# A change to a kernel

A Trainium2 kernel in raw Bass. Each change is traced through the code before it is run; then its result is given, and at the end why.

## The inputs

From the reference program:

~~~python
D_MODEL = 1024
BATCH = 1
SEQ = 256
DEPTH = 2
GRID_W = 64
N_MEM = 256
EPS = 1e-6
POOL_WIDTH = D_MODEL // 2
POOL_GROUPS = 4
POOL_GROUP_W = POOL_WIDTH // POOL_GROUPS
POOL_WINDOWS = (2, 4, 8, 16)
MLA_HEADS = 8
MLA_NOPE = 64
MLA_ROPE = 32
MLA_V = 64
MLA_QK = MLA_NOPE + MLA_ROPE
Q_LORA = D_MODEL // 4
KV_LORA = D_MODEL // 8
ROPE_THETA = 10000.0
Q_BLOCK = 128
W_IN_EVEN = POOL_WIDTH + Q_LORA + KV_LORA + MLA_ROPE
MIX_EVEN = POOL_WIDTH + MLA_HEADS * MLA_V
NA_HEADS = 16
NA_HEAD_DIM = 64
NA_KH = 8
NA_KW = 16
NA_WIDTH = NA_HEADS * NA_HEAD_DIM
MEM_HEADS = 4
MEM_HEAD_DIM = D_MODEL // MEM_HEADS
D_FF = 4 * D_MODEL
N_A = DEPTH // 2
N_B = DEPTH - N_A
D_FF_2 = 2816
D_RNN = 1280
N_GATE_BLOCKS = 5
GATE_BW = D_RNN // N_GATE_BLOCKS
CONV_WIDTH = 4
LRU_C = 8.0
N_HEADS = 16
HEAD_DIM = D_MODEL // N_HEADS
DILATION_PAIRS = ((128, 1), (512, 4), (2048, 16))
N_GROUPS = len(DILATION_PAIRS)
DEEPNORM_ALPHA = float((2 * DEPTH) ** 0.25)
LN_EPS = 1e-5
NEG_INF = -1e30
def setup_inputs(seed=0):
    out = dict(first_inputs(seed))
    for name, value in second_inputs(seed + 1).items():
        if name != "x":
            out[name + "_2"] = value
    return out
def setup_inputs(seed=0):
    import zlib
    import numpy as np
    out = dict(_drawn_inputs(seed))
    spreads = {}
    factors = {'mix_norm_g': 3.968,
     'xattn_norm_g': 8.0,
     'mem_q_g': 8.0,
     'mem_tok_norm_g': 8.0,
     'mem_k_g': 8.0,
     'pool_scale': 4.604,
     'q_lora_g': 8.0,
     'kv_lora_g': 8.0,
     'mla_q_g': 8.0,
     'mla_k_g': 8.0,
     'na_q_g': 8.0,
     'na_k_g': 8.0,
     'na_rpb': 5.233,
     'rg_conv_b_2': 5.529,
     'rg_gate_b_2': 45.699}
    for name, (base, spread) in spreads.items():
        noise = np.random.default_rng([zlib.crc32(name.encode()), seed]).standard_normal(out[name].shape)
        drawn = base * np.exp(spread * noise) if base else spread * noise
        out[name] = __import__('jax').numpy.asarray(drawn.astype(out[name].dtype))
    for name, factor in factors.items():
        out[name] = (out[name] * factor).astype(out[name].dtype)
    return out
~~~

## The kernel

This version passes the check below. Parts that the changes do not touch are left out, as marked.

~~~python
from contextlib import ExitStack
import numpy as np
import concourse.bass as bass
from concourse import mybir
F32 = mybir.dt.float32
F32R = mybir.dt.float32r
ALU = mybir.AluOpType
ACT = mybir.ActivationFunctionType
AX = mybir.AxisListType
P = 128
S = 256
D = 1024
DC = D // P
D_FF = 4096
MEM_HEADS = 4
MLA_HEADS, MLA_NOPE, MLA_ROPE, MLA_QK, MLA_V = 8, 64, 32, 96, 64
NA_HEADS = 16
GRID_W, GRID_H = 64, S // 64
NA_KH, NA_KW = 8, 16
# ... lines 20 to 23 left out
RC = 1280 // P
DILATIONS = (1, 4, 16)
REACH = 128
HEADS = 16
ALPHA = float(4 ** 0.25)
FIRST_MEAN = 6
GELU_A, GELU_B = float(np.sqrt(2 / np.pi) * 0.044715), 1 / 0.044715
NEG = -1e30
RING = 4
SLOT = 11 * P
TRI = 3 * P
STREAM = [("mem_k", 8, 1024, 8), ("mem_v", 8, 1024, 4), ("in_t", 4, 1024, 4), ("in_pool", 4, 1024, 2),
# ... lines 36 to 51 left out
def starts(table, col=1):
    at, out = 0, {}
    for row in table:
        out[row[0]] = at
        at += row[col]
    return out
UNIT0 = starts(STREAM)
ACC0 = starts(STREAM, 3)
# ... lines 60 to 63 left out
RMS = ["mt", "mix0", "xa0", "ff0", "mix1", "xa1", "ff1"]
INPUTS = RMS + ["b2", "ln0", "ln1", "ln2", "ln3", "ln4"]
IN0 = {name: DC * n for n, name in enumerate(INPUTS)}
# ... lines 67 to 73 stand in the diff
PCOL = starts(PARAMS := [
    ("mix0", 8), ("mix1", 8), ("xa0", 8), ("xa1", 8), ("ff0", 8), ("ff1", 8), ("mt", 8), ("mq0", 2),
# ... lines 76 to 82 stand in the diff
    def __init__(self, base, i=0, per=0):
        self.base, self.i, self.per = base, i, per
# ... lines 85 to 94 left out
def turns(eng, n, size, first=0, last=0):
    assert n % size == 0
    g = n // size
    first, last = min(first, g), min(last, max(g - first, 0))
# ... lines 99 to 109 left out
def build(nc, dram, out):
    ctx = ExitStack()
    with ctx:
        def sb(name, shape, dt=F32):
            return ctx.enter_context(nc.sbuf_tensor(name, shape, dt))
        def sem(name):
            return ctx.enter_context(nc.semaphore(name))
# ... lines 117 to 121 left out
        spare = sb("spare", [P, DC, S])
# ... lines 123 to 126 left out
        big = sb("big", [P, 40, S])
        scr = sb("scr", [P, 2304])
        par = sb("par", [P, NPARAM])
        con = sb("con", [P, NCONST])
        tiny = sb("tiny", [P, 84])
        pt = ctx.enter_context(nc.psum_tensor("pt", [P, 8, 512], F32))
        def chunks(t, k, n):
# ... lines 134 to 140 stand in the diff
        sin = con[0:MLA_QK, CCOL["sin"]:CCOL["sin"] + S]
        pool_a = chunks(spare, 0, 8).rearrange("p (s g t) -> p s g t", s=2, g=4)
        dist = chunks(spare, 0, 8)[:, 0:3 * TRI].rearrange("p (g k) -> p g k", g=3)
# ... lines 144 to 149 stand in the diff
        act_c = [scr[:, 1024:1280], scr[:, 1280:1536]]
        sums = [scr[:, 0:1152], scr[:, 1152:2304]]
        na_bias = [scr[:, 1024:1536], scr[:, 1536:2048]]
        na_sums = [scr[:, 0:512], scr[:, 512:1024]]
        eps, lneps = tiny[:, 0:1], tiny[:, 1:2]
# ... lines 155 to 164 left out
        def gain(name, k=0, n=1, rows=P):
            return par[0:rows, PCOL[name] + k:PCOL[name] + k + n]
        loaded = sem("loaded")
        more_loaded = sem("more_loaded")
# ... lines 169 to 177 left out
        acc_free = sem("acc_free")
# ... lines 179 to 188 left out
        step0 = sem("step0")
        hsq_ready = sem("hsq_ready")
# ... lines 191 to 196 stand in the diff
        scores_ready = sem("scores_ready")
        bias_masked = sem("bias_masked")
# ... lines 199 to 256 left out
        def _(pe):
# ... lines 258 to 261 left out
            def project(name, kc, src, wait_src=None, after=None, each=None, within=None, first_k=0):
# ... lines 263 to 287 left out
                for k, i in turns(pe, m_n, size, first=1, last=1):
                    for j in range(size):
# ... lines 290 to 296 left out
                        for h in range(upm):
                            u = Pos(u0 + (k + j) * upm + h, i, size * upm)
                            pe.wait_ge(lo_split, u(1))
                            for kk in range(kpu):
# ... lines 301 to 304 left out
                                mm = three(o, w_hi[:, u.slot(), w], w_lo[:, u.slot(), w],
                                           s_hi[:, first_k + kq, :], s_lo[:, first_k + kq, :],
                                           kq == 0, kq == kc - 1)
                            mm.then_inc(unit_used, 1)
# ... lines 309 to 312 left out
                        if each and k + j > 0:
                            each(Pos(k + j - 1, i, size))
            def from_in(name):
# ... lines 316 to 322 stand in the diff
                    for q in range(4):
                        u = u0 + 4 * n + q
                        pe.wait_ge(lo_split, u + 1)
                        for kk in range(2):
                            k = 2 * q + kk
                            w = slice(kk * 512, kk * 512 + 512)
                            for t in range(2):
                                ts = slice(t * P, t * P + P)
                                o = pt[:, 2 * n + t, :]
                                nc.tensor.matmul(o, in_hi[:, k, ts], w_hi[:, u % RING, w],
                                                 start=(k == 0), stop=False)
                                nc.tensor.matmul(o, in_lo[:, k, ts], w_hi[:, u % RING, w],
                                                 start=False, stop=False)
# ... lines 336 to 341 stand in the diff
                    pe.wait_ge(sq_ready, DC * n + k + 1)
                    mm = nc.tensor.matmul(pt[:, 4, 0:S], ones, y[:, k, :], start=(k == 0), stop=(k == DC - 1))
                mm.then_inc(stat_ready, 1)
            def columns_of_rstd(name, nth):
                pe.wait_ge(rstd_ready, RMS.index(name) + 1)
# ... lines 347 to 352 stand in the diff
                    pe.wait_ge(hsq_ready, n0 + g + 1)
                    if g >= 2:
                        pe.wait_ge(hroot_ready, n0 + g - 1)
                    o = pt[0:rows, 6 + g % 2, :]
                    q = chunks(y, 2 * (g % 2), 2)[0:rows]
                    if split:
                        mm = nc.tensor.matmul(o, mat, q, start=True, stop=True)
                    else:
# ... lines 361 to 369 stand in the diff
                        if name not in BIAS0 and s >= 4:
                            pe.wait_ge(exp_ready, h0 + s - 3)
                        score(s).then_inc(scores_ready, 1)
                    if 2 <= s < heads + 2:
                        h = s - 2
                        pe.wait_ge(probs_ready, h0 + h + 1)
                        if h0 + h:
                            pe.wait_ge(turned_copied, h0 + h)
                        turn(h).then_inc(probs_turned, 1)
                    if s >= 3:
                        h = s - 3
                        pe.wait_ge(turned_copied, h0 + h + 1)
                        if h >= 2:
                            pe.wait_ge(act_ready, ACT0[name] + h - 1)
                        value(h).then_inc(heads_out, 1)
            def scores_of(q, k, parts, banks=4):
                def go(h):
                    for t in range(2):
                        for n in range(parts):
                            mm = nc.tensor.matmul(pt[:, h % banks, t * S:t * S + S], q(h, n)[:, t * P:t * P + P],
                                                  k(h, n), start=(n == 0), stop=(n == parts - 1))
                    return mm
                return go
            def turn_full(h):
                pr = probs(h).rearrange("p (t k) -> p t k", t=2)
                for kt in range(2):
                    for t in range(2):
                        mm = nc.tensor.transpose(pt[:, 6, kt * S + t * P:kt * S + t * P + P],
                                                 pr[:, t, kt * P:kt * P + P], ident)
                return mm
            def value_64(v, width):
                def go(h):
                    r = 64 * (h % 2)
                    for kt in range(2):
                        at = kt * width + h * 64
                        mm = nc.tensor.matmul(pt[r:r + 64, 7, 0:S], v[:, at:at + 64],
                                              probs_t(h)[:, kt * S:kt * S + S],
                                              start=(kt == 0), stop=(kt == 1))
                    return mm
                return go
# ... lines 410 to 433 left out
            for g in range(4):
                mm = nc.tensor.matmul(pt[:, 2 + g // 2, (g % 2) * S:(g % 2) * S + S],
# ... lines 436 to 438 left out
            for h in range(MLA_HEADS):
                u, m = UNIT0["uq"] + h // 4, ACC0["uq"] + h
                pe.wait_ge(lo_split, u + 1)
                if h >= 4:
                    pe.wait_ge(acc_free, m - 3)
                for k in range(2):
                    w = slice(k * 384 + (h % 4) * 96, k * 384 + (h % 4) * 96 + 96)
                    mm = three(pt[0:MLA_QK, h % 4, 0:S], w_hi[:, u % RING, w], w_lo[:, u % RING, w],
                               act_hi[:, 8 + k, :], act_lo[:, 8 + k, :], k == 0, k == 1)
                mm.then_inc(uq_done, 1)
            u, m = UNIT0["ukv"], ACC0["ukv"]
            pe.wait_ge(lo_split, u + 1)
            pe.wait_ge(acc_free, m)
# ... lines 452 to 455 left out
            for t in range(2):
                ts = slice(t * P, t * P + P)
                o = pt[:, 4 + t, :]
                nc.tensor.matmul(o, act_hi[:, 10, ts], w_hi[:, u % RING, 512:1024], start=True, stop=False)
# ... lines 460 to 474 stand in the diff
            project("out_e", 8, acts, lambda k: (act_ready, ACT0["mla"] + (0 if k < 4 else pair(k - 4))))
            def memory_attention(l):
                project(f"mq{l}", 8, ins, from_in(f"xa{l}"), after=lambda: stats(f"xa{l}"))
                head_sums(f"mq{l}", 4, ones, P, False)
                pe.wait_ge(head_normed, NORM0[f"mq{l}"] + 4)
                mem_v = chunks(big, 32, 8)
                def value(h):
                    for n in range(2):
                        for kt in range(2):
                            at = kt * 1024 + h * 256 + n * P
                            mm = nc.tensor.matmul(pt[:, 7 - 2 * (h % 2), n * S:n * S + S], mem_v[:, at:at + P],
# ... lines 486 to 492 left out
            def mlp(l):
                for h in range(2):
                    project(f"ff1_{l}{h}", 8, ins, from_in(f"ff{l}") if h == 0 else None,
                            after=(lambda: stats(f"ff{l}")) if h == 0 else None)
# ... lines 497 to 512 stand in the diff
            def square_sum(n, k):
                pe.wait_ge(lnsq_ready, DC * n + k + 1)
                return nc.tensor.matmul(pt[:, 5, 0:S], ones, spare[:, k, :], start=(k == 0), stop=(k == DC - 1))
            def into_layer_norm(name, kc, wait_src, n, first_k=0):
# ... lines 517 to 519 left out
                def each(m):
                    if m.base < FIRST_MEAN:
                        pe.wait_ge(acc_free, m.shift(m0)(1))
                        mm = nc.tensor.matmul(pt[:, 4, 0:S], ones, y[:, m(), :], start=(m.base == 0),
                                              stop=(m.base == FIRST_MEAN - 1))
                        if m.base == FIRST_MEAN - 1:
                            mm.then_inc(mean_ready, 1)
                def within():
                    for k in range(early):
                        square_sum(n, k)
                project(name, kc, acts, wait_src, each=each, within=within if two else None, first_k=first_k)
                for k in range(early, FIRST_MEAN):
                    square_sum(n, k)
                for k in range(FIRST_MEAN, DC):
                    mm = square_sum(n, k)
                    mm = nc.tensor.matmul(pt[:, 6, 0:S], ones, y[:, k, :], start=(k == FIRST_MEAN),
# ... lines 536 to 585 left out
        def _(act):
            links = [0]
            def link(ins):
                links[0] += 1
                ins.then_inc(act_step, 1)
                act.wait_ge(act_step, links[0])
# ... lines 592 to 599 left out
            def units(name, upm=1, after=None):
                n = UNITS[name]
                size = 4 if n % 4 == 0 else n
                for k, i in turns(act, n, size, last=1):
                    for j in range(size):
                        split(Pos(UNIT0[name] + k + j + RING, i, size))
                        if after and j % upm == upm - 1:
                            after(Pos((k + j) // upm, i, size // upm))
            def prepare(name, src, scaled=True):
                for k in range(DC):
                    if name not in ("mt", "mix0"):
                        act.wait_ge(acc_free, ACC0[PRODUCER[name]] + k + 1)
                    nc.scalar.activation(in_hi[:, k, :], src[:, k, :], ACT.Copy,
                                         scale=gain(name, k) if scaled else 1.0).then_inc(in_hi_ready, 1)
# ... lines 614 to 617 left out
            def root_at(name, at=2):
                def go(m):
                    if m.base == at and isinstance(m.i, int):
                        rms_root(name)
                return go
            def head_squares(name, groups, at, rows, cols, width, ready):
                n0 = NORM0[name]
                for g in range(groups + 1):
                    if g < groups:
                        act.wait_ge(acc_free, ready(g))
                        if g >= 2:
                            act.wait_ge(hsum_ready, n0 + g - 1)
                        nc.scalar.activation(chunks(y, 2 * (g % 2), 2)[0:rows], chunks(big, at + 2 * g, 2)[0:rows],
                                             ACT.Square).then_inc(hsq_ready, 1)
                    if g >= 1:
                        q = g - 1
                        act.wait_ge(hsum_ready, n0 + q + 1)
                        if q >= 2:
# ... lines 636 to 641 stand in the diff
                    if s <= heads:
                        h = s - 1
                        act.wait_ge(max_ready, h0 + h + 1)
                        if bias_load and h + 2 < heads:
# ... lines 646 to 661 left out
            def exps_plain(h):
                for t in range(2):
                    e = nc.scalar.activation(probs(h)[:, t * S:t * S + S], pt[:, h % 4, t * S:t * S + S], ACT.Exp,
                                             bias=nmax[h % 2][:, t:t + 1], accum_out=esum[h % 2][:, t:t + 1])
# ... lines 666 to 696 left out
            act.wait_ge(acc_free, ACC0["in_t"] + 3)
            nc.scalar.activation(chunks(big, 8, 3), chunks(big, 4, 3), ACT.Square).then_inc(hsq_ready, 1)
            n = NORM0["lat"]
            act.wait_ge(hsum_ready, n + 1)
            act.wait_ge(head_normed, n)
            nc.scalar.activation(hroot[0][:, 0:S], pt[:, 6, 0:S], ACT.Sqrt, bias=eps, scale=1.0 / 256)
            nc.scalar.activation(hroot[0][:, S:2 * S], pt[:, 6, S:2 * S], ACT.Sqrt, bias=eps,
                                 scale=1.0 / 128).then_inc(hroot_ready, 1)
            act.wait_ge(head_normed, n + 1)
# ... lines 706 to 708 left out
            for g in range(4):
                nc.scalar.activation(act_hi[:, g, :], pt[:, 2 + g // 2, (g % 2) * S:(g % 2) * S + S], ACT.Copy,
                                     scale=gain("ps", g)).then_inc(act_hi_ready, 1)
            for h in range(MLA_HEADS):
                act.wait_ge(uq_done, h + 1)
                if h == 0:
# ... lines 715 to 720 stand in the diff
                e = nc.scalar.activation(big[0:64, 12 + h, :], pt[r:r + 64, h // 2, 0:S], ACT.Copy)
                if h % 2:
                    e.then_inc(acc_free, 1)
            act.wait_ge(ukv_done, 5)
            act.wait_ge(pool_step, MLA_HEADS)
            for t in range(2):
                nc.scalar.activation(chunks(big, 20, 4)[:, t * 512:t * 512 + 512], pt[:, 4 + t, :], ACT.Copy
                                     ).then_inc(acc_free, 1)
            for u in range(3):
# ... lines 730 to 736 stand in the diff
                    return pt[r:r + 64, 7, 0:S], act_hi[r:r + 64, c, :], act_lo[r:r + 64, c, :]
                return go
            def out_mem(h):
                return pt[:, 7 - 2 * (h % 2), :], chunks(act_hi, 2 * h, 2), chunks(act_lo, 2 * h, 2)
# ... lines 741 to 748 left out
            def mlp(l):
                prepare(f"ff{l}", x)
                for h in range(2):
                    m0, root_m = ACC0[f"ff1_{l}{h}"], root_at(f"ff{l}", 2)
                    def relu_hi(m):
                        act.wait_ge(acc_free, m.shift(m0)(1))
# ... lines 755 to 773 left out
                        split(Pos(u0 + 4 + k + j + RING, i, 4))
                        after(Pos(4 + k + j, i, 4))
# ... lines 776 to 785 stand in the diff
                for t in range(2):
                    for r2 in range(2):
                        r = 2 * t + r2
# ... lines 789 to 795 stand in the diff
            units("out_o")
            memory_attention(1)
            mlp(1)
            def ln_squares(n):
                def after(m):
                    if isinstance(m.i, int) and m.base >= DC - 2:
                        for k in range(DC - 1) if m.base == DC - 2 else [DC - 1]:
                            act.wait_ge(centred, DC * n + k + 1)
                            nc.scalar.activation(spare[:, k, :], y[:, k, :], ACT.Square).then_inc(lnsq_ready, 1)
                return after
            def layer_norm(n, last=False):
                act.wait_ge(var_done, n + 1)
                nc.scalar.activation(root, root, ACT.Sqrt, bias=lneps).then_inc(ln_root, 1)
# ... lines 809 to 888 left out
        def _(dve):
            v = nc.vector
            links = [0]
            def link(ins):
                links[0] += 1
                ins.then_inc(dve_step, 1)
                dve.wait_ge(dve_step, links[0])
# ... lines 896 to 902 left out
            def units(name, upm=1, before=None, after=None, last_split=True):
                n, u0 = UNITS[name], UNIT0[name]
                size = 4 if n % 4 == 0 else n
                for k, i in turns(dve, n, size, last=1):
                    for j in range(size):
                        m = Pos((k + j) // upm, i, size // upm)
                        ends = j % upm == upm - 1
                        if before and ends:
                            dve.wait_ge(unit_used, Pos(u0 + k + j, i, size)(1))
                            before(m)
                        split(Pos(u0 + k + j + RING, i, size))
                        if after and ends:
                            if not before:
                                dve.wait_ge(unit_used, Pos(u0 + k + j, i, size)(1))
                            after(m)
# ... lines 918 to 927 left out
            def rms_reciprocal(name):
                n = RMS.index(name)
                dve.wait_ge(root_ready, n + 1)
                v.reciprocal(rstd, root).then_inc(rstd_ready, 1)
                dve.wait_ge(rstd_ready, n + 1)
            def scaled_to(t, at, name, base=0):
                def go(m):
                    if m.base == 0 and name:
                        rms_reciprocal(name)
                    v.tensor_tensor(t[:, Pos(at + m.base, m.i, m.per)(), :], pt[:, m.base % 4, 0:S], rstd,
                                    ALU.mult).then_inc(acc_free, 1)
                return go
            def add_to_x(name, nb=4):
                def go(m):
                    v.tensor_tensor(x[:, m(), :], x[:, m(), :], pt[:, m.base % nb, 0:S], ALU.add
                                    ).then_inc(acc_free, 1)
                return go
# ... lines 945 to 951 stand in the diff
                        split(Pos(u0 + 4 * n + q + RING))
                    dve.wait_ge(unit_used, u0 + 4 * n + 4)
                    for t in range(2):
                        at = t * width + n * 512
                        if scaled:
                            e = v.tensor_scalar(dest[:, at:at + 512], pt[:, 2 * n + t, :], rcol[:, t:t + 1], None,
                                                ALU.mult)
# ... lines 959 to 964 stand in the diff
                    dve.wait_ge(hroot_ready, n0 + g + 1)
                    r = hroot[g % 2][0:rows]
                    gains = gain_of(g)
                    if len(gains) == 2:
                        link(v.reciprocal(r[:, 0:S], r[:, 0:S]))
                        for c in range(2):
                            o = big[:, at + 2 * g + c, :]
                            e = v.scalar_tensor_tensor(out=o, in0=o, scalar=gains[c], in1=r[:, 0:S],
                                                       op0=ALU.mult, op1=ALU.mult)
                    else:
                        link(v.reciprocal(r, r))
                        o = chunks(big, at + 2 * g, 2)[0:rows]
# ... lines 977 to 985 stand in the diff
                        link(v.reciprocal(rsum[h % 2], esum[h % 2]))
                        norms(h).then_inc(probs_ready, 1)
                    if s < heads:
                        dve.wait_ge(scores_ready, h0 + s + 1)
                        maxes(s).then_inc(max_ready, 1)
                    if s >= 4:
                        h = s - 4
                        dve.wait_ge(act_hi_ready, ACT0[name] + h + 1)
                        o, hi, lo = out_of(h)
                        v.tensor_tensor(lo, o, hi.bitcast(F32), ALU.subtract).then_inc(act_ready, 1)
            def norms_full(h):
# ... lines 997 to 1003 left out
            def maxes_na(h):
# ... lines 1005 to 1028 left out
            v.tensor_scalar(gain("mq0", 0, 4), gain("mq0", 0, 4), 1.0 / 16, None, ALU.mult)
            v.tensor_scalar(gain("mlaq"), gain("mlaq"), float(MLA_QK ** -0.5), None, ALU.mult)
            v.tensor_scalar(gain("naq"), gain("naq"), 0.125, None, ALU.mult)
# ... lines 1032 to 1049 left out
            units("mem_k", after=scaled_to(big, 24, "mt"))
            columns("mt", 1)
# ... lines 1052 to 1057 stand in the diff
                    lat(m)
                else:
                    v.tensor_tensor(big[:, 20, :], pt[:, 3, 0:S], rstd, ALU.mult).then_inc(acc_free, 1)
            units("in_t", after=in_after)
# ... lines 1062 to 1065 left out
            v.tensor_copy(chunks(y, 2, 2), pt[:, 1, :]).then_inc(pool_read, 1)
# ... lines 1067 to 1069 left out
            for k in range(3):
                v.scalar_tensor_tensor(out=big[:, 8 + k, :], in0=big[:, 4 + k, :],
# ... lines 1072 to 1074 left out
                                       ).then_inc(*((head_normed, 1) if k == 2 else (dve_step, 1)))
            links[0] += 2
            for k in range(3):
                dve.wait_ge(act_hi_ready, ACT0["lat"] + k + 1)
# ... lines 1079 to 1081 left out
            for g in range(4):
                v.scalar_tensor_tensor(out=act_lo[:, g, :], in0=pt[:, 2 + g // 2, (g % 2) * S:(g % 2) * S + S],
                                       scalar=gain("ps", g), in1=act_hi[:, g, :].bitcast(F32),
# ... lines 1085 to 1102 stand in the diff
                    return pt[r:r + 64, 7, 0:S], act_hi[r:r + 64, c, :], act_lo[r:r + 64, c, :]
                return go
            def out_mem(h):
                return pt[:, 7 - 2 * (h % 2), :], chunks(act_hi, 2 * h, 2), chunks(act_lo, 2 * h, 2)
# ... lines 1107 to 1142 left out
            mlp(0)
            prepare("mix1", x)
# ... lines 1145 to 1153 stand in the diff
            def into_y(n, nb=4):
                def centre(k):
                    v.scalar_tensor_tensor(out=y[:, k, :], in0=pt[:, 4, 0:S], scalar=-1.0 / (FIRST_MEAN * P),
                                           in1=y[:, k, :], op0=ALU.mult, op1=ALU.add).then_inc(centred, 1)
                def go(m):
                    v.scalar_tensor_tensor(out=y[:, m(), :], in0=x[:, m(), :], scalar=ALPHA,
                                           in1=pt[:, m.base % nb, 0:S], op0=ALU.mult, op1=ALU.add
                                           ).then_inc(acc_free, 1)
                    if isinstance(m.i, int) and m.base == DC - 2:
                        dve.wait_ge(mean_ready, n + 1)
                        for k in range(DC - 1):
                            if k == DC - 2:
                                dve.wait_ge(acc_free, LN_ACC[n] + DC - 1)
                            centre(k)
                    if isinstance(m.i, int) and m.base == DC - 1:
                        dve.wait_ge(acc_free, LN_ACC[n] + DC)
# ... lines 1170 to 1293 left out
        def _(pool):
            g_ = nc.gpsimd
            def squares(name, src):
                n = RMS.index(name)
                for k in range(DC):
                    if name not in ("mt", "mix0"):
                        pool.wait_ge(acc_free, ACC0[PRODUCER[name]] + k + 1)
                    if name == "mix0" and k == 0:
                        pool.wait_ge(hsum_ready, 4)
                    g_.tensor_tensor(y[:, k, :], src[:, k, :], src[:, k, :], ALU.mult).then_inc(sq_ready, 1)
            pool.wait_ge(loaded, 32)
            squares("mt", spare)
            pool.wait_ge(more_loaded, 32)
            squares("mix0", x)
# ... lines 1308 to 1313 stand in the diff
                q0 = [(0, 0), (0, 1), (1, 0), (1, 1)].index((l, h)) * 16
                for k, i in turns(pool, 16, 4):
                    for j in range(4):
# ... lines 1317 to 1319 left out
                        g_.tensor_tensor(sq, r, r, ALU.mult).then_inc(sq_tmp, 1)
# ... lines 1321 to 1323 left out
            def lru_lo(p):
                pool.wait_ge(act_hi_ready, ACT0["lru"] + p + 1)
                g_.tensor_tensor(chunks(act_lo, RC + 2 * p, 2), chunks(big, 2 * p, 2),
                                 chunks(act_hi, RC + 2 * p, 2).bitcast(F32), ALU.subtract).then_inc(act_ready, 1)
# ... lines 1328 to 1390 left out
def stationary(w, units_per_chunk=1):
# ... lines 1392 to 1399 left out
def vectors(*parts):
    return np.concatenate([p.reshape(-1, P) for p in parts]).T
def constants():
# ... lines 1403 to 1409 stand in the diff
        c[MLA_NOPE + d, CCOL["rot"] + MLA_NOPE + half + d] = 1
    col = np.arange(GRID_W)
    c0 = np.clip(col - NA_KW // 2, 0, GRID_W - NA_KW)
    window = (col[None] >= c0[:, None]) & (col[None] < c0[:, None] + NA_KW)
    c[:, CCOL["namask"]:CCOL["namask"] + GRID_W] = np.tile(np.where(window, 0, NEG), (2, 1))
    freqs = (np.float32(10000.0) ** (-np.arange(half, dtype=np.float32) / half)).astype(np.float32)
    ang = (np.arange(S, dtype=np.float32)[:, None] * freqs[None]).astype(np.float32)
    cos, sin = c[:, CCOL["cos"]:CCOL["cos"] + S], c[:, CCOL["sin"]:CCOL["sin"] + S]
    cos[:MLA_NOPE] = 1
    cos[MLA_NOPE:MLA_QK] = np.tile(np.cos(ang).T, (2, 1))
    sin[MLA_NOPE:MLA_QK] = np.tile(np.sin(ang).T, (2, 1))
# ... lines 1421 to 1439 left out
    rows = rpb[:, NA_KH - GRID_H:NA_KH + GRID_H - 1]
    for c in range(GRID_W):
        c0 = min(max(c - NA_KW // 2, 0), GRID_W - NA_KW)
        at = c0 - c + NA_KW - 1
# ... lines 1444 to 1500 left out
    got = r.results[0]["out_0"]
    return np.ascontiguousarray(got.transpose(2, 1, 0).reshape(1, S, D))
~~~

## The check

Each version is built for the chip and then run in the instruction-level simulator with its race detector on. The run must end, and the outputs must be finite and agree with the reference within bounds. A version can fail by a data race, a semaphore race, a deadlock, NaN or inf, wrong values, a read of memory that it has not written, or a refusal by the build. The simulator fills memory that was never written with NaN and refuses most reads of bytes that still belong to an earlier tile. The race detector takes semaphore waits and drains, with what follows from them, as order. Queue order serves between TensorE's matmuls and transposes, except in the row-tile case below; on another engine it does not order a compute instruction's write after an earlier compute instruction's read, whatever the distance. It also counts as data races, when nothing orders them, two engines on one PSUM bank and 32-partition quadrant, reads included; two matmuls from different row tiles of one tiling mode into one bank and quadrant; and two Pool instructions in which different Q7 cores both read or both write the same 16 partitions, the cores being counted from each operand's start partition. A wait on an engine's compute instruction covers its earlier compute instructions. Most reads of SBUF or PSUM bytes last written under another tensor's name are refused, padding included.

## Change 1, to the kernel above

~~~diff
--- before.py
+++ after.py
@@ -67,7 +67,11 @@
 ACT0 = starts([("lat", 3), ("pool", 4), ("mla", 8), ("mem0", 4), ("ff1_00", 16), ("ff1_01", 16), ("na", 16),
                ("mem1", 4), ("ff1_10", 16), ("ff1_11", 16), ("fi00", FC), ("conv", RC), ("lru", RC // 2),
                ("fi01", FC), ("fi10", FC), ("dil", 16), ("fi11", FC)])
-NORM0 = starts([("mem_k", 4), ("lat", 1), ("mla", 8), ("mq0", 4), ("na", 8), ("mq1", 4)])
+NORM0 = starts([("mem_k", 4), ("lat", 1), ("mq0", 4), ("mq1", 4)])
+VEC0 = starts([("mla", 16), ("na", 16)])
+ONCE = {"mla": 1, "na": 2}
+PAIR0 = starts([("mla", 8), ("na", 8)])
+PAIRS = [g + 4 * side for g in range(4) for side in range(2)]
 HEAD0 = starts([("mla", 8), ("mem0", 4), ("na", 16), ("mem1", 4), ("dil", 16)])
 BIAS0 = {"na": 0, "dil": 16}
 LN_ACC = [ACC0[name] for name in ("fo00", "rg_out", "fo01", "fo10", "do", "fo11")]
@@ -76,7 +80,7 @@
     ("mq1", 2), ("mk", 2), ("cq", 2), ("ckv", 1), ("ps", 4), ("mlaq", 1), ("mlak", 1), ("naq", 1),
     ("nak", 1), ("lng", 48), ("lnb", 48), ("cw", 40), ("cb", 10), ("gb", 20), ("lam", 10), ("poolw", 512)])
 NPARAM = sum(n for _, n in PARAMS)
-CCOL = starts(CONSTS := [("ident", 128), ("ones", 128), ("block", 128), ("rot", 96), ("namask", 64),
+CCOL = starts(CONSTS := [("ident", 128), ("ones", 128), ("pick2", 62), ("pick1", 31), ("rot", 96), ("namask", 64),
                          ("cos", 256), ("sin", 256)])
 NCONST = sum(n for _, n in CONSTS)
 class Pos:
@@ -134,7 +138,10 @@
             return t[:, k:k + n, :].rearrange("p k s -> p (k s)")
         ident = con[:, CCOL["ident"]:CCOL["ident"] + P]
         ones = con[:, CCOL["ones"]:CCOL["ones"] + P]
-        block = con[:, CCOL["block"]:CCOL["block"] + P]
+        def pick(name, c):
+            n = HEADS * 2 if name == "na" else 2 * MLA_HEADS
+            col = CCOL["pick2"] + 2 * (HEADS - 1 - c) if name == "na" else CCOL["pick1"] + n - 1 - c
+            return con[0:P if name == "na" else MLA_QK, col:col + n]
         rot = con[0:MLA_QK, CCOL["rot"]:CCOL["rot"] + MLA_QK]
         namask = con[:, CCOL["namask"]:CCOL["namask"] + GRID_W]
         cos = con[0:MLA_QK, CCOL["cos"]:CCOL["cos"] + S]
@@ -144,6 +151,10 @@
         root = scr[:, 1536:1792]
         rstd = scr[:, 1792:2048]
         rcol = scr[:, 2048:2050]
+        cos_g = [scr[0:MLA_QK, 1024:1280], scr[0:MLA_QK, 1280:1536]]
+        rot_g = [scr[0:MLA_QK, 2056:2152], scr[0:MLA_QK, 2152:2248]]
+        turned_sin = [scr[0:MLA_QK, 0:512], scr[0:MLA_QK, 512:1024]]
+        all_rstd = scr[0:32, 0:S]
         hroot = [scr[:, 0:512], scr[:, 512:1024]]
         act_a = [scr[:, 0:256], scr[:, 256:512]]
         act_b = [scr[:, 512:768], scr[:, 768:1024]]
@@ -191,6 +202,13 @@
         hsum_ready = sem("hsum_ready")
         hroot_ready = sem("hroot_ready")
         head_normed = sem("head_normed")
+        vec_sq = sem("vec_sq")
+        vec_sum = sem("vec_sum")
+        vec_root = sem("vec_root")
+        vec_rstd = sem("vec_rstd")
+        spread = sem("spread")
+        vec_normed = sem("vec_normed")
+        rotary_tables = sem("rotary_tables")
         turned = sem("turned")
         rot_cos = sem("rot_cos")
         rotated = sem("rotated")
@@ -316,7 +334,7 @@
                 return lambda k: (in_ready, IN0[name] + k + 1)
             def from_act(name, count=lambda k: k + 1):
                 return lambda k: (act_ready, ACT0[name] + count(k))
-            def project_tokens(name):
+            def project_tokens(name, within=None):
                 u0, halves = UNIT0[name], CHUNKS[name] // 2
                 pe.wait_ge(acc_free, ACC0[name])
                 for n in range(halves):
@@ -336,6 +354,8 @@
                                 mm = nc.tensor.matmul(o, in_hi[:, k, ts], w_lo[:, u % RING, w],
                                                       start=False, stop=(k == DC - 1))
                         mm.then_inc(unit_used, 1)
+                        if within and n == 0 and q == 0:
+                            within()
             def stats(name):
                 n = RMS.index(name)
                 for k in range(DC):
@@ -347,6 +367,21 @@
                 for t in range(2):
                     mm = nc.tensor.transpose(pt[:, 5, t * P:t * P + P], rstd[:, t * P:t * P + P], ident)
                 mm.then_inc(cols_ready, 1)
+            def vec_sum_of(name, c):
+                v0, n = VEC0[name], 32 if name == "na" else 16
+                pe.wait_ge(vec_sq, v0 + c + 1)
+                nc.tensor.matmul(pt[0:n, 6, 0:S], pick(name, c), y[0:P if name == "na" else MLA_QK, c % 8, :],
+                                 start=(c == 0), stop=(c == 15)).then_inc(vec_sum, 1)
+            def spread_pair(name, i, banks):
+                n, rows, per = (32, P, 2) if name == "na" else (16, MLA_QK, 1)
+                if i >= len(banks):
+                    pe.wait_ge(vec_normed, PAIR0[name] + i - len(banks) + 1)
+                for c in range(2):
+                    at = (2 * PAIRS[i] + c) * per
+                    heads = ident[0:n, at:at + per].unsqueeze(2).broadcast_to([n, per, rows // per])
+                    mm = nc.tensor.matmul(pt[0:rows, banks[i % len(banks)], c * S:c * S + S], heads, all_rstd[0:n],
+                                          start=True, stop=True)
+                mm.then_inc(spread, 1)
             def head_sums(name, groups, mat, rows, split):
                 n0 = NORM0[name]
                 for g in range(groups):
@@ -361,9 +396,11 @@
                         nc.tensor.matmul(o[:, 0:S], mat, q[:, 0:S], start=True, stop=False)
                         mm = nc.tensor.matmul(o[:, 0:S], mat, q[:, S:2 * S], start=False, stop=True)
                     mm.then_inc(hsum_ready, 1)
-            def attend(name, heads, score, turn, value):
+            def attend(name, heads, score, turn, value, first=None):
                 h0 = HEAD0[name]
                 for s in range(heads + 3):
+                    if first:
+                        first(s)
                     if s < heads:
                         if name in BIAS0 and s >= 2:
                             pe.wait_ge(biased, BIAS0[name] + s - 1)
@@ -460,15 +497,21 @@
                 nc.tensor.matmul(o, act_lo[:, 10, ts], w_hi[:, u % RING, 512:1024], start=False, stop=False)
                 mm = nc.tensor.matmul(o, act_hi[:, 10, ts], w_lo[:, u % RING, 512:1024], start=False, stop=True)
             mm.then_inc(ukv_done, 1)
-            head_sums("mla", 8, ones[0:MLA_QK, 0:MLA_QK], MLA_QK, True)
-            pe.wait_ge(acc_free, ACC0["out_e"])
-            for g in range(8):
-                pe.wait_ge(head_normed, NORM0["mla"] + g + 1)
-                if g >= 2:
-                    pe.wait_ge(rotated, g - 1)
-                nc.tensor.matmul(pt[0:MLA_QK, g % 2, :], rot, chunks(big, 4 + 2 * g, 2)[0:MLA_QK],
-                                 start=True, stop=True).then_inc(turned, 1)
-            pe.wait_ge(rotated, 8)
+            pe.wait_ge(rotary_tables, 1)
+            for side in range(2):
+                for c in range(8 * side, 8 * side + 8):
+                    vec_sum_of("mla", c)
+                if side == 0:
+                    pe.wait_ge(acc_free, ACC0["out_e"])
+                for g in range(4 * side, 4 * side + 4):
+                    if g >= 4:
+                        pe.wait_ge(rotated, g - 3)
+                    nc.tensor.matmul(pt[0:MLA_QK, g % 4, :], rot_g[side], chunks(big, 4 + 2 * g, 2)[0:MLA_QK],
+                                     start=True, stop=True).then_inc(turned, 1)
+            pe.wait_ge(vec_rstd, ONCE["mla"])
+            for i in range(8):
+                spread_pair("mla", i, (4, 5))
+            pe.wait_ge(vec_normed, PAIR0["mla"] + 8)
             attend("mla", MLA_HEADS, scores_of(lambda h, n: big[0:MLA_QK, 4 + h, :],
                                                lambda h, n: big[0:MLA_QK, 12 + h, :], 1),
                    turn_full, value_64(chunks(big, 20, 4), 512))
@@ -497,16 +540,28 @@
                     project(f"ff2_{l}{h}", 16, acts, from_act(f"ff1_{l}{h}"))
             memory_attention(0)
             mlp(0)
-            project("na_q", 8, ins, from_in("mix1"), after=lambda: stats("mix1"))
-            project("na_k", 8, ins)
+            project("na_q", 8, ins, from_in("mix1"), after=lambda: stats("mix1"),
+                    each=lambda m: [vec_sum_of("na", c) for c in ((0, 1) if m.base == 1 else (m.base,) if m.base else ())])
+            project("na_k", 8, ins, each=lambda m: [vec_sum_of("na", c) for c in ((7, 8) if m.base == 0 else (8 + m.base,))])
             columns_of_rstd("mix1", 2)
-            project_tokens("na_v")
-            head_sums("na", 8, block, P, True)
-            pe.wait_ge(head_normed, NORM0["na"] + 8)
+            project_tokens("na_v", within=lambda: vec_sum_of("na", 15))
+            pe.wait_ge(acc_free, ACC0["na_v"] + 4)
+            pe.wait_ge(vec_rstd, ONCE["na"])
+            for i in range(2):
+                spread_pair("na", i, (2, 3, 4, 5))
             def half(h, base):
                 return big[64 * (h % 2):64 * (h % 2) + 64, base + h // 2, :]
-            attend("na", NA_HEADS, scores_of(lambda h, n: half(h, 0), lambda h, n: half(h, 8), 1, 2),
-                   turn_full, value_64(chunks(big, 16, 8), 1024))
+            na_scores = scores_of(lambda h, n: half(h, 0), lambda h, n: half(h, 8), 1, 2)
+            def na_score(h):
+                if h % 4 == 0:
+                    pe.wait_ge(vec_normed, PAIR0["na"] + h // 2 + 2)
+                mm = na_scores(h)
+                return mm
+            def na_spread(s):
+                if s % 4 == 1 and s < 12:
+                    for i in range(2):
+                        spread_pair("na", s // 4 * 2 + 2 + i, (2, 3, 4, 5))
+            attend("na", NA_HEADS, na_score, turn_full, value_64(chunks(big, 16, 8), 1024), first=na_spread)
             project("out_o", 8, acts, from_act("na", pair))
             memory_attention(1)
             mlp(1)
@@ -636,6 +691,15 @@
                             act.wait_ge(head_normed, n0 + q - 1)
                         nc.scalar.activation(hroot[q % 2][0:rows, 0:cols], pt[0:rows, 6 + q % 2, 0:cols], ACT.Sqrt,
                                              bias=eps[0:rows], scale=1.0 / width).then_inc(hroot_ready, 1)
+            def vec_square(name, c, at):
+                v0, rows = VEC0[name], P if name == "na" else MLA_QK
+                if c >= 8:
+                    act.wait_ge(vec_sum, v0 + c - 7)
+                nc.scalar.activation(y[0:rows, c % 8, :], big[0:rows, at + c, :], ACT.Square).then_inc(vec_sq, 1)
+            def vec_roots(name, rows, width):
+                act.wait_ge(vec_sum, VEC0[name] + 16)
+                nc.scalar.activation(all_rstd[0:rows], pt[0:rows, 6, 0:S], ACT.Sqrt, bias=eps[0:rows],
+                                     scale=1.0 / width).then_inc(vec_root, 1)
             def attend(name, heads, exps, width, out_of, bias_load=None):
                 h0 = HEAD0[name]
                 for s in range(1, heads + 4):
@@ -715,6 +779,9 @@
                     act.wait_ge(act_ready, ACT0["pool"] + 4)
                 nc.scalar.activation(big[0:MLA_QK, 4 + h, :], pt[0:MLA_QK, h % 4, 0:S], ACT.Copy
                                      ).then_inc(acc_free, 1)
+            for c in range(MLA_HEADS):
+                act.wait_ge(acc_free, ACC0["uq"] + c + 1)
+                vec_square("mla", c, 4)
             act.wait_ge(ukv_done, 4)
             for h in range(MLA_HEADS):
                 r = 64 * (h % 2)
@@ -730,7 +797,10 @@
                 act.sem_inc(unit_used, 1)
             for u in range(3):
                 split(Pos(UNIT0["uq"] + RING + u))
-            head_squares("mla", 8, 4, MLA_QK, 512, MLA_QK, lambda g: ACC0["out_e"])
+            for c in range(8, 16):
+                vec_square("mla", c, 4)
+            act.wait_ge(rotated, 8)
+            vec_roots("mla", 16, MLA_QK)
             def out_64(name):
                 def go(h):
                     r, c = 64 * (h % 2), h // 2 + (4 if name == "mla" else 0)
@@ -776,10 +846,17 @@
             memory_attention(0)
             mlp(0)
             prepare("mix1", x)
-            units("na_q", after=root_at("mix1"))
-            units("na_k")
-            units("na_v")
-            head_squares("na", 8, 0, P, 512, 64, lambda g: ACC0["na_v"] + 4)
+            def na_q_after(m):
+                root_at("mix1")(m)
+                for c in range(3) if m.base == 2 else [m.base] if m.base > 2 else []:
+                    act.wait_ge(acc_free, ACC0["na_q"] + c + 1)
+                    vec_square("na", c, 0)
+            def na_k_after(m):
+                act.wait_ge(acc_free, ACC0["na_k"] + m.base + 1)
+                vec_square("na", 8 + m.base, 0)
+            units("na_q", after=na_q_after)
+            units("na_k", after=na_k_after)
+            units("na_v", after=lambda m: vec_roots("na", 32, 64) if m.base == 1 else None)
             def na_bias_load(h):
                 if h >= 2:
                     act.wait_ge(biased, h - 1)
@@ -789,7 +866,6 @@
                         at = (GRID_H - 1 - r) * GRID_W
                         act.dma_start(na_bias[h % 2][64 * r2:64 * r2 + 64, t * S:t * S + S],
                                       dram["rpb"][h, :, at:at + S]).then_inc(bias_landed[h % 2], 16)
-            act.wait_ge(head_normed, NORM0["na"] + 8)
             na_bias_load(0)
             na_bias_load(1)
             attend("na", NA_HEADS, exps_biased, 512, out_64("na"), bias_load=na_bias_load)
@@ -945,7 +1021,21 @@
             def columns(name, nth):
                 dve.wait_ge(cols_ready, nth)
                 link(v.tensor_copy(rcol, pt[:, 5, 0:2 * P].rearrange("p (t c) -> p t c", t=2)[:, :, 0]))
-            def tokens(name, dest, width, scaled=True):
+            def vec_reciprocal(name):
+                rows = 32 if name == "na" else 16
+                dve.wait_ge(vec_root, ONCE[name])
+                v.reciprocal(all_rstd[0:rows], all_rstd[0:rows]).then_inc(vec_rstd, 1)
+            def norm_pair(name, i, at, banks, gain_of=None):
+                g, rows = PAIRS[i], P if name == "na" else MLA_QK
+                dve.wait_ge(spread, PAIR0[name] + i + 1)
+                o = chunks(big, at + 2 * g, 2)[0:rows]
+                r = pt[0:rows, banks[i % len(banks)], :]
+                if gain_of:
+                    e = v.scalar_tensor_tensor(out=o, in0=o, scalar=gain_of(g), in1=r, op0=ALU.mult, op1=ALU.mult)
+                else:
+                    e = v.tensor_tensor(o, o, r, ALU.mult)
+                e.then_inc(vec_normed, 1)
+            def tokens(name, dest, width, scaled=True, between=None):
                 u0, halves = UNIT0[name], CHUNKS[name] // 2
                 for n in range(halves):
                     for q in range(4):
@@ -959,6 +1049,8 @@
                         else:
                             e = v.tensor_copy(dest[:, at:at + 512], pt[:, 2 * n + t, :])
                         e.then_inc(acc_free, 1)
+                    if between and n == 0:
+                        between()
             def head_norms(name, groups, at, rows, gain_of):
                 n0 = NORM0[name]
                 for g in range(groups):
@@ -977,9 +1069,11 @@
                         e = v.scalar_tensor_tensor(out=o, in0=o, scalar=gains[0], in1=r,
                                                    op0=ALU.mult, op1=ALU.mult)
                     e.then_inc(head_normed, 1)
-            def attend(name, heads, maxes, norms, out_of):
+            def attend(name, heads, maxes, norms, out_of, first=None):
                 h0 = HEAD0[name]
                 for s in range(heads + 4):
+                    if first:
+                        first(s)
                     if 2 <= s < heads + 2:
                         h = s - 2
                         dve.wait_ge(exp_ready, h0 + h + 1)
@@ -1052,6 +1146,11 @@
             tokens("mem_v", chunks(big, 32, 8), 1024)
             head_norms("mem_k", 4, 24, P, lambda g: [gain("mk", c) for c in range(2)])
             prepare("mix0", x)
+            dve.wait_ge(more_loaded, 32)
+            for side, name in ((0, "mlaq"), (1, "mlak")):
+                v.tensor_scalar(cos_g[side], cos, gain(name, rows=MLA_QK), None, ALU.mult)
+                e = v.tensor_scalar(rot_g[side], rot, gain(name, rows=MLA_QK), None, ALU.mult)
+            e.then_inc(rotary_tables, 1)
             lat = scaled_to(big, 4, "mix0")
             def in_after(m):
                 if m.base < 3:
@@ -1085,18 +1184,17 @@
                                        op0=ALU.mult, op1=ALU.subtract).then_inc(act_ready, 1)
             for u in range(3):
                 split(Pos(UNIT0["uq"] + RING + u))
-            head_norms("mla", 8, 4, MLA_QK, lambda g: [gain("mlaq" if g < 4 else "mlak", rows=MLA_QK)])
             for g in range(8):
                 dve.wait_ge(turned, g + 1)
-                for c in range(2):
-                    o = big[0:MLA_QK, 4 + 2 * g + c, :]
-                    sn = act_c[c][0:MLA_QK]
-                    link(v.tensor_tensor(sn, pt[0:MLA_QK, g % 2, c * S:c * S + S], sin, ALU.mult))
-                    link(v.tensor_tensor(o, o, cos, ALU.mult))
-                    e = v.tensor_tensor(o, o, sn, ALU.add)
-                    if c == 0:
-                        link(e)
-                e.then_inc(rotated, 1)
+                ts = turned_sin[g % 2].rearrange("p (c s) -> p c s", c=2)
+                link(v.tensor_tensor(ts, pt[0:MLA_QK, g % 4, :].rearrange("p (c s) -> p c s", c=2),
+                                     sin.unsqueeze(1).broadcast_to([MLA_QK, 2, S]), ALU.mult))
+                dve.wait_ge(rot_cos, g + 1)
+                o = chunks(big, 4 + 2 * g, 2)[0:MLA_QK]
+                v.tensor_tensor(o, o, turned_sin[g % 2], ALU.add).then_inc(rotated, 1)
+            vec_reciprocal("mla")
+            for i in range(8):
+                norm_pair("mla", i, 4, (4, 5))
             def out_64(name):
                 def go(h):
                     r, c = 64 * (h % 2), h // 2 + (4 if name == "mla" else 0)
@@ -1145,9 +1243,13 @@
             units("na_q", after=scaled_to(big, 0, "mix1"))
             units("na_k", after=scaled_to(big, 8, None))
             columns("mix1", 3)
-            tokens("na_v", chunks(big, 16, 8), 1024)
-            head_norms("na", 8, 0, P, lambda g: [gain("naq" if g < 4 else "nak")])
-            attend("na", NA_HEADS, maxes_na, norms_full, out_64("na"))
+            tokens("na_v", chunks(big, 16, 8), 1024, between=lambda: vec_reciprocal("na"))
+            def na_norms(s):
+                if s == 0 or (s % 4 == 1 and s < 12):
+                    for i in range(2):
+                        norm_pair("na", (s + 3) // 4 * 2 + i, 0, (2, 3, 4, 5),
+                                  lambda g: gain("naq" if g < 4 else "nak"))
+            attend("na", NA_HEADS, maxes_na, norms_full, out_64("na"), first=na_norms)
             units("out_o", after=add_to_x("out_o"))
             memory_attention(1)
             mlp(1)
@@ -1308,6 +1410,13 @@
             pool.wait_ge(acc_free, ACC0["in_t"] + 4)
             for h in range(MLA_HEADS):
                 g_.tensor_copy(big[64:96, 12 + h, :], big[64:96, 20, :]).then_inc(pool_step, 1)
+            pool.wait_ge(rotary_tables, 1)
+            for g in range(8):
+                pool.wait_ge(turned, g + 1)
+                pool.wait_ge(vec_sq, VEC0["mla"] + 2 * g + 2)
+                o = big[0:MLA_QK, 4 + 2 * g:6 + 2 * g, :]
+                g_.tensor_tensor(o, o, cos_g[g // 4].unsqueeze(1).broadcast_to([MLA_QK, 2, S]), ALU.mult
+                                 ).then_inc(rot_cos, 1)
             squares("xa0", x)
             def relu_square(l, h):
                 name = f"ff1_{l}{h}"
@@ -1403,7 +1512,9 @@
     c = np.zeros((P, NCONST), np.float32)
     c[:, CCOL["ident"]:CCOL["ident"] + P] = np.eye(P)
     c[:, CCOL["ones"]:CCOL["ones"] + P] = 1
-    c[:, CCOL["block"]:CCOL["block"] + P] = np.kron(np.eye(2), np.ones((64, 64)))
+    c[:64, CCOL["pick2"] + 30] = 1
+    c[64:, CCOL["pick2"] + 31] = 1
+    c[:, CCOL["pick1"] + 15] = 1
     half = MLA_ROPE // 2
     for d in range(half):
         c[MLA_NOPE + half + d, CCOL["rot"] + MLA_NOPE + d] = -1
~~~

### Trace

1. Hunks in order.
- Tables: `NORM0` drops mla and na. `VEC0`, `ONCE`, `PAIR0` and `PAIRS` are added.
- Constants: `block` becomes `pick2` (62 columns) and `pick1` (31).
- Views on `scr`: `cos_g` 1024:1536, `rot_g` 2056:2248, `turned_sin` 0:1024, `all_rstd` rows 0:32, columns 0:256. Seven semaphores are added.
- PE: `within` in `project_tokens`; `vec_sum_of` (bank 6), `spread_pair`, and `first` in `attend`. The mla block uses banks 0 to 3 for rotation and 4, 5 for spreading. The na block spreads over banks 2 to 5, partly inside `attend`.
- ACT: `vec_square` into `y`, `vec_roots` into `all_rstd`. The wait on `head_normed` before `na_bias_load` goes.
- DVE: `vec_reciprocal`, `norm_pair`, rotary tables, new rotation, `na_norms` inside `attend`.
- Pool: in-place multiply by `cos_g`. Constants are filled to match.

2. Do the selectors pick the right rows? For mla, `col = pick1 + 15 - c`, width 16, with the one at offset 15, so output column c is set; at c=0 the slice ends at 31. For na the slice starts at 2(15-c), and ones at 30 and 31 land at 2c and 2c+1; at c=0 it ends at 62. Both fit.

3. Does the mla algebra hold? `rot_g` scales row k of the stationary operand by its gain, so the product is rot applied to gain times x. `cos_g` carries the same gain. The rstd is one number per head and token, so it may be applied afterwards. Squares read raw `big[4+c]`; Pool overwrites only after `vec_sq` reaches 2g+2 and `turned` reaches g+1. DVE adds after `rot_cos` g+1. That order is complete.

4. mla banks. PE waits `acc_free, ACC0["out_e"]` before rotation g=0, so banks 0 to 5 are evacuated. At g=4 bank 0 is reused after `rotated` 1, at g=7 bank 3 after 4. The bank 6 group of 16 matmuls has one start, and the rotations between c=7 and c=8 are in other banks. Spreads i=2..7 wait `vec_normed` i-1, so banks 4 and 5 alternate safely.

5. mla scratch. `turned_sin[g%2]` is rewritten at g+2; the add of g precedes the linked multiply of g+1, whose completion DVE waits for. `all_rstd` overlaps `turned_sin[0]`, but ACT waits `rotated` 8 before `vec_roots`. This closes.

6. `y` reuse in mla: c=8 writes `y[0]` after `vec_sum` 1, c=15 writes `y[7]` after `vec_sum` 8. PE issues sums 0..7 before needing `vec_sq` 9, so no cycle appears.

7. na sums. The printed `each` call starts at chunk index 1 with base 0. For na_q, bases 1..6 give c=0..6; na_k base 0 gives 7, 8; bases 1..6 give 9..14; na_v gives 15. That is sixteen. ACT's first squares come at unit 2 after `root_at`, which by its count stands after the stats reads of `y`. Where the `after` callback sits in `project` is left out. If it precedes `each(1)`, no wait is circular. `vec_roots` at na_v unit 1 waits `vec_sum` 32, and PE issues c=15 after na_v unit 0.

8. Removed wait before the bias DMAs: `na_bias[1]` is 1536:2048, which covers `root` and `rstd`. Could PE still read `rstd` for `columns_of_rstd`? ACT has waited `vec_sum` 32, whose matmul is later on PE than those transposes. DVE's uses for na_k end before `acc_free` na_k+8, which ACT also waited on. The removal costs nothing here.

9. na spreading inside `attend`: how long must `all_rstd` live? PE spreads pairs 0, 1 before `attend`, then `na_spread` runs at s=1 (pairs 2, 3), s=5 (4, 5) and s=9 (6, 7). Each matmul reads `all_rstd[0:n]`, n=32, that is `scr[0:32, 0:256]`. So these bytes must survive until s=9.

10. Who writes them meanwhile? `na_sums = [scr[:, 0:512], scr[:, 512:1024]]` is the buffer for the biased scores of even and odd heads. The body of `maxes_na` is left out, yet the printed waits show its use: scores have only two banks (`scores_of(..., 1, 2)`), and PE reuses a bank on `biased` s-1, not on `exp_ready`. The biased scores must therefore leave PSUM, and `na_sums` is the named [P, 512] pair for that. Head 0 fills `scr[:, 0:512]`, over `all_rstd`.

11. Run s=0 and s=1. DVE at s=0: `na_norms(0)` normalises pairs 0, 1; then `dve.wait_ge(scores_ready, h0 + 1)` and `maxes(0)` writes `na_sums[0]`. PE at s=0: `na_score(0)` waits `vec_normed` PAIR0+2 and increments `scores_ready`. PE at s=1: `spread_pair("na", 2, ...)` and pair 3 read `all_rstd`. With four banks, `i >= len(banks)` is false for i=2, 3, so no wait stands in front.

12. Does anything order the two? DVE's write is released by score 0, which comes before the spreads on PE, so that wait does not cover them. DVE waits on `spread` for pairs 2, 3 only in `na_norms(1)`, after `maxes(0)` is issued. In the other direction PE waits on `biased` first at s=2. The read in TensorE and the write from DVE on `scr[0:32, 0:256]` are unordered: a write after read across two engines with no semaphore.

13. Later trips: at s=5 the rstd bytes hold head 2 or 4's biased scores, so pairs 4 to 7 would be scaled by finite garbage. Values would be wrong too, but that is met after the race at s=1.

14. Remaining: `norm_pair` has one PSUM tensor and SBUF others, legal on VectorE; the Trainium skill's PSUM page limits it to one PSUM tensor input. Pool touches only SBUF. The na spread banks 2 to 5 are disjoint from scores 0, 1, turn 6 and value 7. Pairs 4 to 7 wait `vec_normed` 1 to 4 of the na series.

15. Weighing: the mla half closes everywhere. The na half keeps `all_rstd` live under `na_sums[0]`. The collision is structural on every schedule, and the unordered pair at s=1 comes before the certain corruption at s=5. The forecast is a data race on `scr[0:32, 0:256]`, with hidden `maxes_na` lines as the only reservation.

Verdict before the run: it fails with a data race (chance of passing: 6 in 100).

### Result

The version was refused by the build.

~~~text
AssertionError: matmul: the stationary operand (lhsT) lowers to [[1021, 16], [1, 1], [0, 96]], which must be a [K, M] pattern with exactly one free dimension (got 3 dims including the partition dim); slice or rearrange lhsT so its free dims merge (the compiler back end: "RHS AP can only have one free dimension")
  line 1610, in kernel: build(nc, dram, out)
  line 274, in build: @block_.tensor
  line 513, in _: spread_pair("mla", i, (4, 5))
  line 382, in spread_pair: mm = nc.tensor.matmul(pt[0:rows, banks[i % len(banks)], c * S:c * S + S], heads, all_rstd[0:n],
~~~

## Trying a fix

The message says that the stationary operand of `spread_pair("mla", 0, (4, 5))` has two free dimensions, [1, 1] and [0, 96], on 16 partitions; 1021 is the row of `con`. The line `heads = ident[0:n, at:at + per].unsqueeze(2).broadcast_to(...)` makes them. For na it would give [1, 2] and [0, 64], which cannot merge. A repair needs one free dimension: one repeated identity column per head, so na takes two matmuls, into partitions 0:64 and 64:128. Steps 9 to 12 also found a fault behind this refusal: `spread_pair` reads `all_rstd` inside `attend` while the biased scores likely fill `na_sums[0]` at `scr[:, 0:512]`. Columns 2056:2312 lie past `na_sums`, `na_bias` and `rcol`; `rot_g` there is finished before `vec_roots`. So `scr` gains 8 columns, against the 35 that `con` lost.

~~~diff
--- before.py
+++ after.py
@@ -130,5 +130,5 @@
         act_lo = sb("act_lo", [P, FC, S], F32R)
         big = sb("big", [P, 40, S])
-        scr = sb("scr", [P, 2304])
+        scr = sb("scr", [P, 2312])
         par = sb("par", [P, NPARAM])
         con = sb("con", [P, NCONST])
@@ -155,5 +155,5 @@
         rot_g = [scr[0:MLA_QK, 2056:2152], scr[0:MLA_QK, 2152:2248]]
         turned_sin = [scr[0:MLA_QK, 0:512], scr[0:MLA_QK, 512:1024]]
-        all_rstd = scr[0:32, 0:S]
+        all_rstd = scr[0:32, 2056:2056 + S]
         hroot = [scr[:, 0:512], scr[:, 512:1024]]
         act_a = [scr[:, 0:256], scr[:, 256:512]]
@@ -379,7 +379,9 @@
                 for c in range(2):
                     at = (2 * PAIRS[i] + c) * per
-                    heads = ident[0:n, at:at + per].unsqueeze(2).broadcast_to([n, per, rows // per])
-                    mm = nc.tensor.matmul(pt[0:rows, banks[i % len(banks)], c * S:c * S + S], heads, all_rstd[0:n],
-                                          start=True, stop=True)
+                    m = rows // per
+                    for j in range(per):
+                        head = ident[0:n, at + j:at + j + 1].broadcast_to([n, m])
+                        mm = nc.tensor.matmul(pt[j * m:j * m + m, banks[i % len(banks)], c * S:c * S + S], head,
+                                              all_rstd[0:n], start=True, stop=True)
                 mm.then_inc(spread, 1)
             def head_sums(name, groups, mat, rows, split):
~~~

Each stationary operand becomes a single step-0 run of 96 or 64 columns. The na halves share one row tile and write different quadrants, and the increment on the last matmul covers all. `all_rstd` now outlives the spreads at s=1, 5 and 9, and the mla write still follows `rotated` 8, after the last read of `rot_g`. Risks are a left-out view on columns 2056:2312, the broadcast of a one-column slice, and an untested order in left-out lines. A pass is more likely than not. Chance of passing: 68 in 100.

The patched version failed with a data race.

~~~text
RaceCondition: Single-core race (core 0)
READ(big) without proper synchronization with prior op WRITE(big) which is Activation instruction #84, but this READ is only synchronized with Activation instructions through #76.
Prior Instruction I-12856 : ACT Activation wait:S[ukv_done]>=4 out=[dt.float32@big_set+3072:[[10240, 64], [1, 256]]] in=[dt.float32@pt_set:[[4096, 64], [1, 256]], 0, 1, 0] func=ActivationFunctionType.Copy 
Current Instruction I-12881 : ACT Activation wait:S[vec_sum]>=1 out=[dt.float32@y_set:[[2048, 96], [1, 256]]] in=[dt.float32@big_set+3072:[[10240, 96], [1, 256]], 0, 1, 0] func=ActivationFunctionType.Square  update:S[vec_sq]++1
~~~

### A second try, on top of the first

The first fault is gone: the build accepts the one-column operands, and a race that the refusal hid now shows, in the mla half that no edit touched. The race is inside ACT. The prior write is a Copy of `pt[0:64]` to column 3072 of `big`, that is chunk 12, 64 rows; the read is the Square of `vec_square("mla", 8, 4)` over 96 rows of that chunk. Its only wait, `vec_sum` 1, follows the first square, which ACT issued before these copies. Thus it covers ACT through #76, not #84. The added loop `for c in range(8, 16)` lost the wait on `ACC0["out_e"]` that `head_squares` had carried. A repair must wait for all eight copies; the old count does, since the last `big[0:64, ...]` copy and both value copies increment `acc_free`.

~~~diff
--- before.py
+++ after.py
@@ -800,4 +800,5 @@
             for u in range(3):
                 split(Pos(UNIT0["uq"] + RING + u))
+            act.wait_ge(acc_free, ACC0["out_e"])
             for c in range(8, 16):
                 vec_square("mla", c, 4)
~~~

The wait covers chunks 12 to 19, even-numbered heads included, because an increment covers earlier ACT instructions. Its counts all come from instructions before it, so it cannot close a cycle; PE waits for the same count before rotation. In na the squares already wait on `acc_free` chunk by chunk, and `norm_pair` is ordered through `vec_root`. What remains untested is everything after this point, the moved `all_rstd` and the na half among it. A pass is more likely than not. Chance of passing: 70 in 100.

The patched version passed the check.

The pass, not repeated on a chip, confirms one-column operands and the restored wait, which cure both shown faults. Moving `all_rstd` was not tested alone and rests on a guess at the left-out `maxes_na`. Given up: 8 columns of `scr` and two more matmuls per na pair. The wait also takes in the value copies; `ACC0["ukv"] + 4` would likely do. "The mla half that no edit touched" is false: the first try edited its operand and `all_rstd`.

## Why change 1 failed

The builder's rule decides the refusal: outside DoubleRow, a matmul's stationary operand must lower to a [K, M] pattern with exactly one free dimension once its free dims that can merge have merged. Before the change, the printed matmuls that summed heads took plain slices such as `ones[0:MLA_QK, 0:MLA_QK]` and `block`, so the rule was met.

The second fault has its own rule. Queue order on ACT does not make a read wait for an earlier ACT write; a semaphore wait or a drain must cover that write. The old `head_squares("mla", ...)` waited on `ACC0["out_e"]` before its squares, and the change replaced the call without carrying that wait over. The squares of `c = 8` to `15` therefore read what ACT had just copied into `big`. The first eight squares each wait on `acc_free`, so they were covered.

On a chip. The build refuses this version, so no program exists and nothing reaches a chip.

The trace in hindsight. Step 9 quoted the moving operand `all_rstd[0:n]`, but no step expanded the stationary one, `heads`. Step 14, the operand legality check, looked at `norm_pair`, Pool and banks. Writing out [16, 1, 96] and [32, 2, 64] would have shown two free dimensions, and the build comes before any race.

Step 15's "The mla half closes everywhere" was false. Steps 3 and 6 followed the squares against Pool and PE, but not against the ACT copies that fill chunks 12 to 19. The second run showed that race.

The overlap of `all_rstd` with `na_sums[0]` in steps 9 to 13 is plausible, but no run showed it. The patched version moved `all_rstd` before any run reached the na half.

To carry over. When a change feeds a matmul a stationary operand that is not a plain slice, such as one built with `unsqueeze`, `broadcast_to` or `rearrange`, write out its [step, count] list and check that one free dimension remains. When a helper call is removed, check each wait inside it, those on the same engine's own writes included, and carry over every one whose order is still needed and that no other wait gives.
